# Last expert pair: hidden rows turned in two halves, and the previous pair's combines moved earlier among its products

A Trainium2 kernel in raw Bass, reviewed for correctness before it was run.

## The reference

~~~python
import numpy as np
import jax, jax.numpy as jnp
from jax import lax
D_MODEL = 2048
BATCH = 1
SEQ = 256
DEPTH = 1
CHUNK = 64
D_MIX = D_MODEL
D_A = D_MIX // 2
D_B = D_MIX // 4
D_C = D_MIX - D_A - D_B
CONV_A = 3
GMLP_BLOCK = 128
HEADS_B = 4
HEAD_DIM_B = D_B // HEADS_B
CONV_C = 31
D_IN = 3 * D_A + 2 * D_B + 2 * D_C
N_EXPERTS = 32
N_GROUPS = 8
EXPERTS_PER_GROUP = N_EXPERTS // N_GROUPS
TOP_K = 2
D_EXPERT = D_MODEL // 4
MOE_BLOCK = 256
LN_EPS = 1e-5
DEEPNORM_ALPHA = (2 * DEPTH) ** 0.25
DEEPNORM_BETA = (8 * DEPTH) ** -0.25
kernel_name = "hybrid_conv_gmlp_conformer_grouped_moe_deepnorm"
def layer_norm(x, g, b):
    xf = x.astype(jnp.float32)
    mu = jnp.mean(xf, axis=-1, keepdims=True)
    var = jnp.mean(jnp.square(xf - mu), axis=-1, keepdims=True)
    y = (xf - mu) * lax.rsqrt(var + LN_EPS) * g.astype(jnp.float32) + b.astype(jnp.float32)
    return y.astype(x.dtype)
def causal_dwconv(x, w):
    k, c = w.shape
    return lax.conv_general_dilated(
        x, w[:, None, :].astype(x.dtype), window_strides=(1,), padding=[(k - 1, 0)],
        dimension_numbers=("NWC", "WIO", "NWC"), feature_group_count=c)
def spatial_mask(dtype):
    pos = np.arange(GMLP_BLOCK) // CHUNK
    return jnp.asarray(pos[None, :] <= pos[:, None], dtype=dtype)
def hybrid_mixer(x, w_in, conv_a, gate_ws, gate_bs, ln_v_g, ln_v_b,
                 conv_c, conv_c_b, ln_c_g, ln_c_b, w_out):
    bsz, seq, _ = x.shape
    h = jnp.einsum("bsd,de->bse", x, w_in)
    cuts = [int(c) for c in np.cumsum([D_A, D_A, D_A, D_B, D_B, D_C])]
    b_gate, c_gate, xa, u, v, ca, cg = jnp.split(h, cuts, axis=-1)
    y_a = b_gate * causal_dwconv(c_gate * xa, conv_a)
    vn = layer_norm(v, ln_v_g, ln_v_b)
    vb = vn.reshape(bsz, seq // GMLP_BLOCK, GMLP_BLOCK, HEADS_B, HEAD_DIM_B)
    ws = gate_ws * spatial_mask(gate_ws.dtype)[None]
    z = jnp.einsum("hij,bnjhd->bnihd", ws, vb) + gate_bs.T[None, None, :, :, None]
    y_b = u * z.reshape(bsz, seq, D_B)
    glu = ca * jax.nn.sigmoid(cg)
    y_c = causal_dwconv(glu, conv_c) + conv_c_b
    y_c = jax.nn.silu(layer_norm(y_c, ln_c_g, ln_c_b))
    y = jnp.concatenate([y_a, y_b, y_c], axis=-1)
    return jnp.einsum("bse,ed->bsd", y, w_out)
def grouped_moe(x, w_router, b_router, w1, w3, w2):
    bsz, seq, d = x.shape
    xt = x.reshape(-1, d)
    t = xt.shape[0]
    s = jax.nn.sigmoid(jnp.einsum("td,de->te", xt.astype(jnp.float32),
                                  w_router.astype(jnp.float32)))
    sel = (s + b_router.astype(jnp.float32)).reshape(t, N_GROUPS, EXPERTS_PER_GROUP)
    group_score = lax.top_k(sel, TOP_K)[0].sum(-1)
    g_idx = jnp.argmax(group_score, axis=-1)
    cand = jnp.take_along_axis(sel, g_idx[:, None, None], axis=1)[:, 0]
    _, local = lax.top_k(cand, TOP_K)
    e_idx = g_idx[:, None] * EXPERTS_PER_GROUP + local
    s_sel = jnp.take_along_axis(s, e_idx, axis=1)
    gates = s_sel / jnp.sum(s_sel, axis=-1, keepdims=True)
    m = t * TOP_K
    flat_e = e_idx.reshape(m)
    flat_t = jnp.arange(m, dtype=jnp.int32) // TOP_K
    flat_g = gates.reshape(m)
    order = jnp.argsort(flat_e)
    se = flat_e[order]
    counts = jnp.bincount(flat_e, length=N_EXPERTS)
    padded = (counts + MOE_BLOCK - 1) // MOE_BLOCK * MOE_BLOCK
    pend = jnp.cumsum(padded)
    pstart = pend - padded
    start = jnp.cumsum(counts) - counts
    dest = pstart[se] + jnp.arange(m) - start[se]
    n_blocks = -(-m // MOE_BLOCK) + N_EXPERTS
    p = n_blocks * MOE_BLOCK
    slot_t = jnp.full((p,), t, jnp.int32).at[dest].set(flat_t[order])
    slot_g = jnp.zeros((p,), jnp.float32).at[dest].set(flat_g[order])
    blk_e = jnp.minimum(jnp.searchsorted(pend, jnp.arange(n_blocks) * MOE_BLOCK, side="right"),
                        N_EXPERTS - 1)
    x_pad = jnp.concatenate([xt, jnp.zeros((1, d), xt.dtype)], axis=0)
    def expert_block(args):
        tok, e = args
        xb = x_pad[tok]
        hb = jax.nn.silu(xb @ w1[e]) * (xb @ w3[e])
        return hb @ w2[e]
    y_slots = lax.map(expert_block, (slot_t.reshape(n_blocks, MOE_BLOCK), blk_e))
    y_slots = y_slots.reshape(p, d) * slot_g[:, None].astype(y_slots.dtype)
    y = jax.ops.segment_sum(y_slots, slot_t, num_segments=t + 1)[:t]
    return y.reshape(bsz, seq, d)
def setup_inputs(seed: int = 0) -> dict:
    key = jax.random.key(seed)
    ks = jax.random.split(key, 24)
    L, D, E, F = DEPTH, D_MODEL, N_EXPERTS, D_EXPERT
    nrm = lambda k, shape, scale: jax.random.normal(k, shape, jnp.float32) * scale
    return {
        "x": nrm(ks[0], (BATCH, SEQ, D), 1.0),
        "ln_in_g": 1.0 + nrm(ks[1], (D,), 0.02),
        "ln_in_b": nrm(ks[2], (D,), 0.02),
        "w_in": nrm(ks[3], (L, D, D_IN), D ** -0.5),
        "conv_a": nrm(ks[4], (L, CONV_A, D_A), CONV_A ** -0.5),
        "gate_ws": nrm(ks[5], (L, HEADS_B, GMLP_BLOCK, GMLP_BLOCK), GMLP_BLOCK ** -0.5),
        "gate_bs": 1.0 + nrm(ks[6], (L, HEADS_B, GMLP_BLOCK), 0.1),
        "ln_v_g": 1.0 + nrm(ks[7], (L, D_B), 0.02),
        "ln_v_b": nrm(ks[8], (L, D_B), 0.02),
        "conv_c": nrm(ks[9], (L, CONV_C, D_C), CONV_C ** -0.5),
        "conv_c_b": nrm(ks[10], (L, D_C), 0.02),
        "ln_c_g": 1.0 + nrm(ks[11], (L, D_C), 0.02),
        "ln_c_b": nrm(ks[12], (L, D_C), 0.02),
        "w_out": nrm(ks[13], (L, D_MIX, D), DEEPNORM_BETA * D_MIX ** -0.5),
        "ln1_g": 1.0 + nrm(ks[14], (L, D), 0.02),
        "ln1_b": nrm(ks[15], (L, D), 0.02),
        "w_router": nrm(ks[16], (D, E), D ** -0.5),
        "b_router": nrm(ks[17], (E,), 0.01),
        "w1": nrm(ks[18], (L, E, D, F), D ** -0.5),
        "w3": nrm(ks[19], (L, E, D, F), D ** -0.5),
        "w2": nrm(ks[20], (L, E, F, D), DEEPNORM_BETA * F ** -0.5),
        "ln2_g": 1.0 + nrm(ks[21], (L, D), 0.02),
        "ln2_b": nrm(ks[22], (L, D), 0.02),
    }
def reference(x, ln_in_g, ln_in_b, w_in, conv_a, gate_ws, gate_bs, ln_v_g, ln_v_b,
              conv_c, conv_c_b, ln_c_g, ln_c_b, w_out, ln1_g, ln1_b,
              w_router, b_router, w1, w3, w2, ln2_g, ln2_b):
    h = layer_norm(x, ln_in_g, ln_in_b)
    for l in range(DEPTH):
        mix = hybrid_mixer(h, w_in[l], conv_a[l], gate_ws[l], gate_bs[l], ln_v_g[l], ln_v_b[l],
                           conv_c[l], conv_c_b[l], ln_c_g[l], ln_c_b[l], w_out[l])
        h = layer_norm(DEEPNORM_ALPHA * h + mix, ln1_g[l], ln1_b[l])
        ffn = grouped_moe(h, w_router, b_router, w1[l], w3[l], w2[l])
        h = layer_norm(DEEPNORM_ALPHA * h + ffn, ln2_g[l], ln2_b[l])
    return h
_drawn_inputs = setup_inputs
def setup_inputs(seed=0):
    import zlib
    import numpy as np
    out = dict(_drawn_inputs(seed))
    spreads = {}
    factors = {'ln_v_g': 8.0,
     'ln_v_b': 14.447,
     'conv_c_b': 3.38,
     'ln_c_g': 13.762,
     'ln_c_b': 8.0,
     'ln2_g': 7.641,
     'ln2_b': 7.818}
    for name, (base, spread) in spreads.items():
        noise = np.random.default_rng([zlib.crc32(name.encode()), seed]).standard_normal(out[name].shape)
        drawn = base * np.exp(spread * noise) if base else spread * noise
        out[name] = __import__('jax').numpy.asarray(drawn.astype(out[name].dtype))
    for name, factor in factors.items():
        out[name] = (out[name] * factor).astype(out[name].dtype)
    return out
~~~

## The kernel before

This version passed the check below.

Parts that the change does not touch are left out, as marked.

~~~python
from contextlib import ExitStack
import concourse.bass as bass
from concourse import mybir
P = 128
F32 = mybir.dt.float32
F32R = mybir.dt.float32r
I32 = mybir.dt.int32
ALU = mybir.AluOpType
ACT = mybir.ActivationFunctionType
AX_X = mybir.AxisListType.X
EPS = 1e-5
ALPHA = 2.0 ** 0.25
FAR = 1e30
def hybrid_layer(nc, x, ln_in_g, ln_in_b, w_in, conv_a, gate_ws, gate_bs, ln_v_g, ln_v_b,
                 conv_c, conv_c_b, ln_c_g, ln_c_b, w_out, ln1_g, ln1_b, w_router, b_router,
                 w1, w3, w2, ln2_g, ln2_b, out):
    _, SEQ, D = x.shape
    TT = SEQ // P
    KT = D // P
    TAPS_A, D_A = conv_a.shape[1:]
    TAPS_C, D_C = conv_c.shape[1:]
    HEADS = gate_ws.shape[1]
    BLK = gate_ws.shape[2]
    D_B = ln_v_g.shape[1]
    E = w_router.shape[1]
    FE = w1.shape[3]
    FT = FE // P
    CW = 512
    CT = CW // P
    NG, GE = 8, 4
    CAP = 64
    BLOCKS = SEQ // CAP
    PAIRS = E // 2
    NC = D // CW
    N_IN = w_in.shape[2] // CW
    N_OUT = NC
    N_MIX = N_IN + N_OUT
    STEP_UNITS = 12
    SLOTS = 8
    TWO = 2
    HALF = KT // 2
    SPLIT_FILLS = 32
    COMBINED = (4, 2)
    EXTRA = SLOTS
    ROW_A = TAPS_C + 3
    ROWS = ROW_A + 2 * TAPS_A
    PAD_A, PAD_C = TAPS_A - 1, TAPS_C - 1
    assert TT == 2 and BLK == P and D_A == 2 * CW and D_B == D_C == CW and HEADS == CT
    assert TWO * STEP_UNITS % SLOTS == 0 and PAIRS % TWO == 0
    UNIT = 4
    UNITS = KT // UNIT
    U_LEN = UNIT * CW
    UNIT_FLOATS = 2 * U_LEN
    assert UNIT_FLOATS == HALF * CW == TT * D
    N_UNITS = N_MIX * UNITS
    SPLITS = 3
    PRODUCTS = ((0, 0), (0, 1), (1, 0))
    GROUPS = KT // 4
# ... lines 59 to 64 left out
    N_FIRST = 4
    assert len(in_cols) == N_IN
    with ExitStack() as ctx:
        def sb(name, shape, dt=F32):
            return ctx.enter_context(nc.sbuf_tensor(name, shape, dt))
        def sem(name):
            return ctx.enter_context(nc.semaphore(name))
# ... lines 72 to 83 left out
        psum = ctx.enter_context(nc.psum_tensor("psum", [P, 8, CW], F32))
# ... lines 85 to 156 left out
        gathered = area_c[:].rearrange("p k s -> p (k s)")[:, 0:KT * P].rearrange("p (k s) -> p k s", k=KT)
        hidden_t_2 = area_c[:].rearrange("p k s -> p (k s)")[:, KT * P:KT * P + CW].rearrange("p (f s) -> p f s", f=FT)
        one_hot_t_2 = nc.alloc_sbuf_tensor_at("one_hot_t_2", [P, TT, P], F32R, offset=c_at + 4 * (KT * P + CW))
        s_brt = sem("router_shift_loaded")
        s_rt, s_g2, s_gain = sem("router_weights_loaded"), sem("ln2_rows_loaded"), sem("gain_loaded")
# ... lines 162 to 171 left out
        loaded_again = [sem(f"expert_half_loaded_again{i}") for i in range(SLOTS)]
        s_wide, s_third, s_tail = ([sem(f"last_{name}_columns_loaded{f}") for f in range(FT)]
                                   for name in ("wide", "third", "fourth"))
        high_ready, low_ready = sem("high_ready"), sem("low_ready")
        in_high, in_low = sem("in_high_ready"), sem("in_low_ready")
        consts = sem("consts_ready")
        units_done = sem("units_done")
        experts_done = sem("expert_units_done")
        drained = [sem(f"psum_drained{i}") for i in range(3)]
        extra_ready, extra_drained = sem("extra_ready"), sem("extra_drained")
        dve_step = sem("dve_step")
        var_ready, root_ready = sem("var_ready"), sem("root_ready")
        scale_ready, normed, stats_done = sem("norm_scale_ready"), sem("normed"), sem("stats_done")
        h0_ready, vn_ready, conv_c_step = sem("h0_ready"), sem("vn_ready"), sem("conv_c_step")
        z_ready, z_used, y_b_done = sem("z_ready"), sem("z_used"), sem("y_b_done")
        c_mean, c_sq, c_var, c_varused, c_norm, yc_done = (
            sem(n) for n in ("c_mean_ready", "c_squares_ready", "c_var_ready", "c_var_used", "c_normed", "y_c_done"))
        conv_step = sem("conv_a_step")
        x1_ready, rows_scaled = sem("scaled_x1_ready"), sem("ln1_rows_scaled")
        rows_spread, first_sums, s_rows = sem("ln1_rows_spread"), sem("first_tile_sums"), sem("ln1_rows_loaded")
        tile0_done, part_ready, part_kept = sem("first_tile_products_done"), sem("logit_part_ready"), sem("logit_part_kept")
        normed_late = sem("second_half_normed")
        w_sums_ready, rows_summed, rows_kept = sem("w_sums_ready"), sem("rows_summed"), sem("rows_kept")
        r_turned, r_kept, logits_fixed = sem("sums_turned"), sem("sums_kept"), sem("logits_fixed")
        logits_ready, probs_ready, picks_ready, ranks_ready = (
            sem(n) for n in ("logits_ready", "probs_ready", "picks_ready", "ranks_ready"))
        flag_ready = sem("flag_ready")
        onehot_ready = sem("onehot_ready")
        slot_gates_ready, slot_gates_kept = sem("slot_gates_ready"), sem("slot_gates_kept")
        y_high_ready, gates_done = sem("y_high_ready"), sem("token_gates_ready")
        gather_ready, gather_drained = sem("gather_ready"), sem("gather_drained")
        silu_ready, hidden_ready = sem("silu_ready"), sem("hidden_ready")
        ht_ready, ht_drained = sem("hidden_t_ready"), sem("hidden_t_drained")
        gt_ready, gt_drained = sem("onehot_t_ready"), sem("onehot_t_drained")
        y_ready, y_drained = sem("y_ready"), sem("y_drained")
        comb_ready, comb_added = sem("combined_ready"), sem("combined_added")
        y_out, first_added = sem("y_out"), sem("last_combined_first_tile_added")
        def slot_of(m):
            assert m != EXTRA
            return m if m < EXTRA else (m - 1) % SLOTS
        LATE = STEP_UNITS * PAIRS - SLOTS - 2
        PRODUCTS_DONE = (STEP_UNITS - 1) * (PAIRS - 2) + 4 * UNITS + FT - 1
        def arrivals(m):
            return 16 * sum(2 if i < SPLIT_FILLS else 1
                            for i in range(m + 1) if i != EXTRA and slot_of(i) == slot_of(m))
        SPREAD_BANKS = (6, 4, 6, 0)
        def quarter_of(m, r):
            if m == EXTRA:
                return (flat_d[:, 0:D], area_c[:].rearrange("p k s -> p (k s)")[:, KT * P:KT * P + D])[r]
            return slots[slot_of(m)][:, r * D:(r + 1) * D]
        def chunk_psum(n):
            b = 2 * (n % 3)
            return psum[:, b:b + 2, :]
        def channel_psum(n):
            return chunk_psum(n).rearrange("p b (c s) -> p (b c) s", s=SEQ)
        def spread(row):
            return row.partition_broadcast(P)
        def group_of(g, t):
            half, r = divmod(g, 2)
            rows_of = area_a[:, t, half * D // 2:(half + 1) * D // 2].rearrange("p (s k) -> p k s", s=P)
            return (area_b[:, t, g * CW:(g + 1) * CW].rearrange("p (k s) -> p k s", k=UNIT),
                    rows_of[:, r * UNIT:(r + 1) * UNIT])
        block = ctx.enter_context(nc.Block())
        @block.sync
        def _(sp):
# ... lines 237 to 242 left out
            def half_matrix(j, pair):
                part, i = divmod(j, 2)
                return (w1, w3, w2)[part // 2][0, 2 * pair + i].rearrange("(h p r) d -> h p (r d)", h=2, p=P)[part % 2]
            def load_small():
                sp.dma_start(rows[0:TAPS_C, :], conv_c[0]).then_inc(s_small, 16)
# ... lines 248 to 307 left out
            N_HALVES = PAIRS * STEP_UNITS
# ... lines 309 to 316 left out
            LAST = N_HALVES - 2 * SLOTS
# ... lines 318 to 333 left out
            for j in range(0, UNITS, 2):
                last_unit_used(j)
                load_pair(LAST + SLOTS + j, UNITS + j, PAIRS - 1)
            def load_columns(m, at, i, f, first, end, signal):
                rows_of = w2[0, E - 2 + i].rearrange("(h p r) d -> h p r d", h=2, p=P)[f // 2][:, f % 2]
                width = (end - first) * CW
                sp.dma_start(slots[slot_of(m)][:, at * width:(at + 1) * width], rows_of[:, first * CW:end * CW]).then_inc(signal, 16)
            last_unit_used(SLOTS - 4)
            for f in range(FT):
# ... lines 343 to 402 left out
        CONSTS = 9
        @block.tensor
        def _(pe):
# ... lines 406 to 415 left out
            pe.wait_ge(s_ln, 16 * 2)
            pe.transpose(psum[:, 7, 0:2 * KT], ln_rows, ident[0:2 * KT, 0:2 * KT]).then_inc(ln_turned, 1)
            def keep_clock(n, bank):
                for _ in range(n):
# ... lines 420 to 482 left out
            pe.transpose(psum[:, 6, CT * ROWS:CT * ROWS + 2 * KT], ln_rows,
                         ident[0:2 * KT, 0:2 * KT]).then_inc(extra_ready, 1)
            pe.wait_ge(s_ws, 16)
            for h in range(HEADS):
# ... lines 487 to 583 left out
            def gather(it, b, g):
# ... lines 585 to 589 left out
                mm.then_inc(gather_ready, 1)
            def arrived(m):
                pair = (m // 2 * 2, m // 2 * 2 + 1)
                if m % 2 == 0:
# ... lines 594 to 601 left out
            def arrived_again(i2, n):
                fills = TWO * STEP_UNITS // SLOTS
                pair = (n // 2 * 2, n // 2 * 2 + 1)
                if n % 2 == 0:
                    for one in pair:
                        pe.wait_ge(loaded_again[one % SLOTS], 16 * fills * (i2 - PAIRS // TWO) + 16 * (one // SLOTS + 1))
                return [[slots[one % SLOTS][:, r * D:(r + 1) * D] for r in range(2)] for one in pair]
            def combine(it, c):
                if c == 0:
                    pe.wait_ge(gt_drained, it + 1)
                pe.wait_ge(y_drained, NC * it + max(c + 1, 2))
                if c >= 2:
# ... lines 614 to 619 left out
            def combine_apart(it, c):
                if c == 0:
                    pe.wait_ge(gt_drained, PAIRS)
                    pe.wait_ge(ht_drained, PAIRS)
                pe.wait_ge(y_drained, NC * it + c + 1)
                pe.wait_ge(comb_added, NC * it + c - 1)
# ... lines 626 to 630 left out
            def slot_gates(it, b):
# ... lines 632 to 636 left out
                mm.then_inc(slot_gates_ready, 1)
            def unit_products(it, s, halves_of, behind, first=False, units=range(2 * UNITS)):
                for j in units:
                    if j < UNITS:
# ... lines 641 to 649 left out
                    if j == 1:
                        if not first:
                            pe.wait_ge(gt_drained, it)
                        slot_gates(it, s)
                        if first:
# ... lines 655 to 661 left out
                    if behind and j in (3, 5):
                        combine(it - 1, j - 3)
                        combine(it - 1, j - 2)
            def turn_hidden(it, s):
                pe.wait_ge(hidden_ready, it + 1)
                for f in range(FT):
                    mm = pe.transpose(psum[:, 0, f * P:(f + 1) * P], hidden[:, f * P:(f + 1) * P], ident[:])
                mm.then_inc(ht_ready, 1)
                for t in range(TT):
                    mm = pe.transpose(psum[:, 1, t * P:(t + 1) * P], one_hot[:, s, t, :], ident[:])
                mm.then_inc(gt_ready, 1)
            def turn_between(it, s, first=False):
                pe.wait_ge(onehot_ready, it + 2)
                if not first:
# ... lines 676 to 678 left out
                gather(it + 1, 1 - s, 1)
                pe.wait_ge(ht_drained, it + 1)
            def hidden_rows(f, halves):
                w = [half[f % 2].rearrange("p (c d) -> p c d", c=NC) for half in halves]
                for c in range(NC):
                    for i in range(2):
                        mm = pe.matmul(psum[i * CAP:(i + 1) * CAP, 4 + c, :],
                                       hidden_t[:, f, i * CAP:(i + 1) * CAP], w[i][:, c, :],
                                       start=f == 0, stop=f == FT - 1)
                    if f == FT - 1:
                        mm.then_inc(y_ready, 1)
                if f < FT - 1:
                    mm.then_inc(experts_done, 1)
            def step(it, first=False):
                s = it % TWO
                unit_products(it, s, lambda j: arrived(STEP_UNITS * it + j), not first, first)
                turn_between(it, s, first)
                if first:
                    pe.wait_ge(x1_ready, NC - 1)
                for f in range(FT):
                    hidden_rows(f, arrived(STEP_UNITS * it + 2 * UNITS + f))
                    if first and f == 1:
                        pe.wait_ge(gt_drained, 1)
                        spread_rows(NC - 1)
                if first:
                    pe.wait_ge(x1_ready, NC)
            def step_again(i2, s):
                it = TWO * i2 + s
                pe.wait_ge(comb_added, NC * it)
                unit_products(it, s, lambda j: arrived_again(i2, STEP_UNITS * s + j), False)
                turn_between(it, s)
                for f in range(FT):
                    hidden_rows(f, arrived_again(i2, STEP_UNITS * s + 2 * UNITS + f))
                pe.wait_ge(gather_drained, 4 * (it + 1) + 2)
                for c in range(NC):
                    combine(it, c)
            def last_rows(f, c, halves, signal):
                pe.wait_ge(signal[f], 16 * 2)
                for i in range(2):
                    mm = pe.matmul(psum[i * CAP:(i + 1) * CAP, 4 + c, :], hidden_t_2[:, f, i * CAP:(i + 1) * CAP],
                                   halves[i], start=f == 0, stop=f == FT - 1)
                if f == FT - 1:
                    mm.then_inc(y_ready, 1)
                elif c == 0:
                    mm.then_inc(experts_done, 1)
            def last_two_steps():
                a, b = PAIRS - 2, PAIRS - 1
                start = STEP_UNITS * a
                unit_products(a, a % TWO, lambda j: arrived(start + j), True)
                turn_between(a, a % TWO)
                unit_products(b, b % TWO, lambda j: arrived(start + 2 * UNITS + j), False, units=range(UNITS))
                for f in range(FT):
                    hidden_rows(f, arrived(start + 3 * UNITS + f))
                for units in (range(UNITS, UNITS + 2), range(UNITS + 2, 2 * UNITS)):
                    unit_products(b, b % TWO, lambda j: arrived(start + 3 * UNITS + j), False, units=units)
                    combine(a, units[0] - UNITS)
                    combine(a, units[0] - UNITS + 1)
                turn_hidden(b, b % TWO)
                pe.wait_ge(ht_drained, PAIRS)
                wide = [slots[slot_of(STEP_UNITS * PAIRS - 4 + i)].rearrange("p (f c d) -> p f c d", f=FT, c=2) for i in range(2)]
                narrow = [slots[slot_of(STEP_UNITS * PAIRS - 4 + c)].rearrange("p (i f d) -> p i f d", i=2, f=FT) for c in range(2, NC)]
                pe.wait_ge(comb_added, NC * b - 1)
                for f in range(FT):
                    for c in range(2):
                        last_rows(f, c, [wide[i][:, f, c, :] for i in range(2)], s_wide)
                pe.wait_ge(y_drained, NC * b)
                for f in range(FT):
                    last_rows(f, 2, [narrow[0][:, i, f, :] for i in range(2)], s_third)
                    if f == 1:
                        combine_apart(b, 0)
                combine_apart(b, 1)
                for f in range(FT):
                    if f == FT - 1:
                        combine_apart(b, 2)
                    last_rows(f, 3, [narrow[1][:, i, f, :] for i in range(2)], s_tail)
                combine_apart(b, 3)
            pe.wait_ge(onehot_ready, 1)
            for g in range(2):
                pe.wait_ge(normed, 2 * TT + TT * (g + 1))
                gather(0, 0, g)
            for it in range(PAIRS - 2):
                step(it, it == 0)
            last_two_steps()
            pe.wait_ge(flag_ready, 1)
            more = pe.value_load(overflow[0:1, 0:1], min_val=0, max_val=1)
            with pe.If(more > 0):
                pe.wait_ge(onehot_ready, PAIRS + 1)
                pe.wait_ge(ht_drained, PAIRS)
                pe.wait_ge(gt_drained, PAIRS)
                pe.wait_ge(comb_added, NC * PAIRS)
                gather(PAIRS, 0, 0)
                gather(PAIRS, 0, 1)
                with pe.Fori(PAIRS // TWO, BLOCKS * PAIRS // TWO) as i2:
                    for s in range(TWO):
                        step_again(i2, s)
                pe.nop()
# ... lines 775 to 777 left out
        def _(act):
# ... lines 779 to 794 left out
            def high(u):
                act.wait_ge(raw_loaded[u % UNITS], 16 * (u // UNITS + 1))
                if u >= SPLITS:
                    act.wait_ge(units_done, u - SPLITS + 1)
                act.activation(w_high[u % SPLITS][:], raw_unit(u), ACT.Copy).then_inc(high_ready, 1)
            def input_plain(g):
                t, k = divmod(4 * g, KT)
                act.wait_ge(extra_ready, g + 1)
                for j in range(4):
                    ins = act.activation(area_d[:, k + j, t * P:(t + 1) * P], psum[:, g, j * P:(j + 1) * P],
                                         ACT.Identity, scale=ln_chan[:, 0, k + j:k + j + 1],
                                         bias=ln_chan[:, 1, k + j:k + j + 1])
                ins.then_inc(h_cm_ready[1], 1)
            def input_high(g):
                t, k = divmod(4 * g, KT)
                e, n = brought[g]
                act.wait_ge(h_cm_ready[e], n + 1)
                at = slice(k, k + 4), slice(t * P, (t + 1) * P)
                act.activation(in_part[0][:, at[0], at[1]], area_d[:, at[0], at[1]], ACT.Copy).then_inc(in_high, 1)
            root(1, slice(0, 1))
            normalise_tile(0)
            act.wait_ge(ln_turned, 1)
            act.activation(ln_chan[:, 0:2], psum[:, 7, 0:2 * KT].rearrange("p (r k) -> p r k", r=2),
                           ACT.Copy).then_inc(ln_chan_ready, 1)
            act.wait_ge(ln_chan_ready, 1)
            root(2, slice(1, 2))
# ... lines 821 to 835 left out
            def keep_small():
                act.wait_ge(extra_ready, TT * KT // 4 + 1)
                act.activation(chan[:], psum[:, 6, 0:CT * ROWS].rearrange("p (c r) -> p c r", c=CT),
                               ACT.Copy).then_inc(extra_drained, 1)
                act.activation(ln_chan[:, 2:4], psum[:, 6, CT * ROWS:CT * ROWS + 2 * KT].rearrange(
                    "p (r k) -> p r k", r=2), ACT.Copy).then_inc(extra_drained, 1)
                act.wait_ge(extra_ready, TT * KT // 4 + 2)
                wsp = psum[:, 7, :].rearrange("p (h i) -> p h i", h=HEADS)
                act.activation(ws_t[0:P // 2], wsp[0:P // 2], ACT.Copy)
                act.activation(ws_t[P // 2:P, :, BLK // 2:], wsp[P // 2:P, :, BLK // 2:],
                               ACT.Copy).then_inc(extra_drained, 1)
            def after_chunk(n):
                act.wait_ge(units_done, UNITS * (n + 1))
                if n == 0:
                    act.activation(plain, channel_psum(n), ACT.Copy).then_inc(drained[0], 1)
                elif n == 1:
                    act.activation(sigm, channel_psum(n), ACT.Sigmoid).then_inc(drained[1], 1)
                elif n == 3:
                    act.activation(u_cm, channel_psum(n), ACT.Copy).then_inc(drained[0], 1)
                elif n == 4 or n == 7:
                    if n == 4:
                        act.wait_ge(conv_c_step, CT)
                    else:
                        act.wait_ge(drained[2], 2)
                    act.activation(plain, channel_psum(n), ACT.Copy).then_inc(drained[1], 1)
            def silu_c():
                act.wait_ge(c_norm, 1)
# ... lines 863 to 866 left out
            def output_high(q):
# ... lines 868 to 876 left out
                rows_q = slice(4 * q, 4 * q + 4)
                act.activation(in_part[0][:, rows_q, :], area_d[:, rows_q, :], ACT.Copy).then_inc(in_high, 1)
            def keep_sums(c):
                for t in range(TT):
                    act.wait_ge(r_turned, TT * c + t + 1)
                    act.activation(area_d[:, CT * c:CT * (c + 1), t * P:(t + 1) * P],
                                   psum[:, 6 + t, :].rearrange("p (j s) -> p j s", j=CT),
                                   ACT.Copy).then_inc(r_kept, 1)
            for u in range(1, N_UNITS):
                if u >= SPLITS:
# ... lines 887 to 903 left out
                if u == UNITS * N_IN + 2:
                    act.wait_ge(rows_summed, 1)
                    act.activation(logit_rows, psum[:, 6, 0:2 * E].rearrange("p (r e) -> p r e", r=2),
                                   ACT.Copy).then_inc(rows_kept, 1)
                for c in range(2):
                    if u == UNITS * (N_IN + 2 + c):
# ... lines 910 to 915 left out
            act.wait_ge(part_ready, 1)
            act.activation(logit_part, psum[:, 4, 0:SEQ], ACT.Copy).then_inc(part_kept, 1)
            keep_sums(3)
            root(4, slice(0, TT))
# ... lines 920 to 925 left out
            def keep_gathered(it, groups):
                for g in groups:
                    act.wait_ge(gather_ready, 4 * it + g + 1)
                    for k in range(4 * g, 4 * g + 4):
                        ins = act.activation(gathered[:, k, :], psum[:, 2 + g % 2, k % 4 * P:(k % 4 + 1) * P],
                                             ACT.Identity, scale=gain[:, 0, k:k + 1], bias=gain[:, 1, k:k + 1])
                    ins.then_inc(gather_drained, 1)
            def keep_y_high(it, c, close=False):
                act.wait_ge(y_ready, NC * it + c + 1)
                if c >= 2 or close:
                    act.wait_ge(comb_ready, NC * it + c - 1)
                act.activation(y_high[:, c % 2, :], psum[:, 4 + c, :], ACT.Copy).then_inc(y_high_ready, 1)
            def keep_slot_gates(it):
                act.wait_ge(slot_gates_ready, it + 1)
                act.activation(slot_gate[0:CAP], psum[0:CAP, 3, 0:1], ACT.Copy)
                act.activation(slot_gate[CAP:P], psum[CAP:P, 3, 1:2], ACT.Copy).then_inc(slot_gates_kept, 1)
            def keep_turned(it, hidden_to, one_hot_to):
                act.wait_ge(ht_ready, it + 1)
                act.activation(hidden_to, psum[:, 0, :].rearrange("p (f s) -> p f s", f=FT),
                               ACT.Copy).then_inc(ht_drained, 1)
                act.wait_ge(gt_ready, it + 1)
                act.activation(one_hot_to[:], psum[:, 1, 0:TT * P].rearrange("p (t s) -> p t s", t=TT),
                               ACT.Copy).then_inc(gt_drained, 1)
            def step(it, behind):
                if behind:
                    keep_y_high(it - 1, 0)
                    keep_y_high(it - 1, 1)
                keep_slot_gates(it)
                keep_gathered(it, (2, 3))
                if behind:
                    keep_y_high(it - 1, 2)
                    keep_y_high(it - 1, 3)
                act.wait_ge(experts_done, (STEP_UNITS - 1) * it + UNITS)
                act.activation(silu_h, psum[:, 0, :], ACT.Silu).then_inc(silu_ready, 1)
                keep_gathered(it + 1, (0,))
                keep_turned(it, hidden_t, one_hot_t)
                keep_gathered(it + 1, (1,))
            def last_step():
                it = PAIRS - 1
                keep_slot_gates(it)
                keep_gathered(it, (2, 3))
                act.wait_ge(experts_done, (STEP_UNITS - 1) * (it - 1) + 3 * UNITS)
                act.activation(silu_h, psum[:, 0, :], ACT.Silu).then_inc(silu_ready, 1)
                for c in range(NC):
                    keep_y_high(it - 1, c)
                keep_turned(it, hidden_t_2, one_hot_t_2)
                for c in range(NC):
                    keep_y_high(it, c, True)
            act.wait_ge(s_gain, 16 * 2)
            keep_gathered(0, (0, 1))
            for it in range(PAIRS - 1):
                step(it, it > 0)
            last_step()
            act.wait_ge(flag_ready, 1)
            more = act.value_load(overflow[0:1, 0:1], min_val=0, max_val=1)
            with act.If(more > 0):
                keep_gathered(PAIRS, (0, 1))
                with act.Fori(PAIRS, BLOCKS * PAIRS) as it:
                    step(it, False)
                    for c in range(NC):
                        keep_y_high(it, c)
                act.nop()
            with act.Else():
                act.nop()
            root(5, slice(0, TT))
        @block.vector
        def _(dve):
            v = nc.vector
            steps = [0]
            def link(ins):
                steps[0] += 1
                ins.then_inc(dve_step, 1)
                dve.wait_ge(dve_step, steps[0])
            def variance(t):
                v.tensor_scalar(rstd[:, t, 0], mv[:, t, 1], EPS, None, ALU.add).then_inc(var_ready, 1)
            def inverse_root(n, t):
# ... lines 1002 to 1029 left out
            def input_plain(g):
                t, k = divmod(4 * g, KT)
                dve.wait_ge(extra_ready, g + 1)
                for j in range(4):
                    ins = v.tensor_scalar(area_d[:, k + j, t * P:(t + 1) * P],
                                          psum[:, g, j * P:(j + 1) * P], ln_chan[:, 0, k + j:k + j + 1],
                                          ln_chan[:, 1, k + j:k + j + 1], ALU.mult, ALU.add)
                ins.then_inc(h_cm_ready[0], 1)
            def low(u):
                dve.wait_ge(high_ready, u + 1)
# ... lines 1040 to 1058 left out
            def conv_c_taps(first, end):
                for k in range(first, end):
                    for c in range(CT):
# ... lines 1062 to 1068 left out
                        else:
                            ins = v.scalar_tensor_tensor(out=yc[:, c, :], in0=src, scalar=tap, in1=yc[:, c, :],
                                                         op0=ALU.mult, op1=ALU.add)
                        ins.then_inc(conv_c_step, 1)
            v_ps = chunk_psum(2)
            def v_statistics():
# ... lines 1075 to 1125 left out
            def conv_a_taps(a, begin, end):
                first = CT * TAPS_A * a
                for k in range(begin, end):
                    for c in range(CT):
# ... lines 1130 to 1135 left out
                        else:
                            ins = v.scalar_tensor_tensor(out=work[:, c, :], in0=src, scalar=tap, in1=work[:, c, :],
                                                         op0=ALU.mult, op1=ALU.add)
                        ins.then_inc(conv_step, 1)
            def gate_a(a):
                n = N_FIRST + 3 * a + 2
# ... lines 1142 to 1243 left out
            dve.wait_ge(scale_ready, TT * 2)
            def t2(ap):
                return ap.rearrange("p (t e) -> p t e", t=TT)
            def g4(ap):
                return ap.rearrange("p (g e) -> p g e", e=GE)
            probs, sel, picks, wins, small = (rt[:, n, :] for n in (0, 1, 5, 6, 7))
# ... lines 1250 to 1255 left out
            for t in range(TT):
# ... lines 1257 to 1259 left out
                if t < TT - 1:
                    link(ins)
            ins.then_inc(logits_fixed, 1)
            link(v.tensor_scalar(scale1[:], rstd[:, :, 2], 1.0, None, ALU.mult))
            dve.wait_ge(probs_ready, 1)
# ... lines 1265 to 1268 left out
            NGT = TT * NG
# ... lines 1270 to 1292 left out
            def place(it, b):
                now = rank[:, :, bass.ds(2 * it, 2)].unsqueeze(3).to_broadcast([P, TT, 2, CAP])
                v.tensor_tensor(one_hot[:, b].rearrange("p t (i s) -> p t i s", i=2),
                                slot_no[:].rearrange("p (t i) s -> p t i s", t=TT), now,
                                ALU.is_equal).then_inc(onehot_ready, 1)
# ... lines 1298 to 1308 left out
            link(v.tensor_reduce(best[:, 0:1], psum[:, 1, 2 * E:3 * E], AX_X, ALU.max))
            link(v.tensor_tensor(small, probs, picks, ALU.mult))
            v.tensor_scalar(overflow[:], best[:, 0:1], float(CAP), None, ALU.is_gt).then_inc(flag_ready, 1)
            dve.wait_ge(flag_ready, 1)
            link(v.tensor_reduce(best, t2(small), AX_X, ALU.add))
            link(v.reciprocal(best, best))
            for b in range(BLOCKS + 1):
                ins = v.tensor_tensor(gate[:, :, b * E:(b + 1) * E], t2(small),
                                      best.unsqueeze(2).to_broadcast([P, TT, E]), ALU.mult)
            ins.then_inc(gates_done, 1)
            for b in range(1, BLOCKS + 1):
                link(v.tensor_scalar(rank[:, :, b * E:(b + 1) * E], rank[:, :, 0:E], -1.0 * CAP * b, None, ALU.add))
            def place_ahead(it, s, behind):
                if behind:
                    dve.wait_ge(gt_ready, it)
                place(it + 1, 1 - s)
            def hide(it, last=False):
                dve.wait_ge(silu_ready, it + 1)
                dve.wait_ge(slot_gates_kept, it + 1)
                if last:
                    dve.wait_ge(experts_done, PRODUCTS_DONE)
                else:
                    dve.wait_ge(experts_done, (STEP_UNITS - 1) * it + 2 * UNITS)
                for h in range(2):
                    cols = slice(h * CW // 2, (h + 1) * CW // 2)
                    ins = v.scalar_tensor_tensor(out=hidden[:, cols].rearrange("p (r n) -> p n r", r=2),
                                                 in0=silu_h[:, cols].rearrange("p (n r) -> p n r", r=2),
                                                 scalar=slot_gate[:],
                                                 in1=psum[:, 1, cols].rearrange("p (n r) -> p n r", r=2),
                                                 op0=ALU.mult, op1=ALU.mult)
                ins.then_inc(hidden_ready, 1)
            def keep_y_low(it, c):
                dve.wait_ge(y_high_ready, NC * it + c + 1)
                v.tensor_tensor(y_low[:, c % 2, :], psum[:, 4 + c, :], y_high[:, c % 2, :].bitcast(F32),
                                ALU.subtract).then_inc(y_drained, 1)
            def add_combined(it, c, at, done=False):
                dve.wait_ge(comb_ready, NC * it + c + 1)
                cols = slice(c * CW, (c + 1) * CW)
                v.tensor_tensor(area_a[:, 0, cols], area_a[:, 0, cols], psum[:, at, :], ALU.add)
                v.tensor_tensor(area_a[:, 1, cols], area_a[:, 1, cols], psum[:, at + 1, :],
                                ALU.add).then_inc(comb_added, 1)
                if done:
                    dve.wait_ge(comb_added, NC * it + c + 1)
                    v.bn_stats(stats[:, 0, c, :], area_a[:, 0, cols])
                    v.bn_stats(stats[:, 1, c, :], area_a[:, 1, cols]).then_inc(stats_done, 1)
            def add_last(c):
                dve.wait_ge(comb_ready, NC * (PAIRS - 1) + c + 1)
                cols = slice(c * CW, (c + 1) * CW)
                for t in range(TT):
                    v.tensor_tensor(area_a[:, t, cols], area_a[:, t, cols], psum[:, 2 * (c % 2) + t, :],
                                    ALU.add).then_inc(comb_added if t == TT - 1 else first_added, 1)
            def last_statistics(c, t):
                cols = slice(c * CW, (c + 1) * CW)
                if t == 0:
                    dve.wait_ge(first_added, c + 1)
                    v.bn_stats(stats[:, 0, c, :], area_a[:, 0, cols])
                else:
                    dve.wait_ge(comb_added, NC * (PAIRS - 1) + c + 1)
                    v.bn_stats(stats[:, 1, c, :], area_a[:, 1, cols]).then_inc(stats_done, 1)
            def last_two_columns():
                last_statistics(1, 0)
# ... lines 1370 to 1384 left out
            def scaled_x1(c):
# ... lines 1386 to 1394 left out
                for t in range(TT):
                    ins = v.scalar_tensor_tensor(out=area_a[:, t, cols], in0=area_a[:, t, cols],
                                                 scalar=scale1[:, t:t + 1], in1=psum[:, b + 1, :],
                                                 op0=ALU.mult, op1=ALU.add)
                ins.then_inc(x1_ready, 1)
            for it in range(PAIRS):
                if it < PAIRS - 1:
# ... lines 1402 to 1428 left out
            with dve.If(more > 0):
                last_two_columns()
                dve.wait_ge(gt_ready, PAIRS)
                place(PAIRS, 0)
                with dve.Fori(PAIRS // TWO, BLOCKS * PAIRS // TWO) as i2:
# ... lines 1434 to 1455 left out
_INS = ["x", "ln_in_g", "ln_in_b", "w_in", "conv_a", "gate_ws", "gate_bs", "ln_v_g", "ln_v_b", "conv_c",
        "conv_c_b", "ln_c_g", "ln_c_b", "w_out", "ln1_g", "ln1_b", "w_router", "b_router", "w1", "w3", "w2",
        "ln2_g", "ln2_b"]
def kernel(**inputs):
# ... lines 1460 to 1465 left out
    for name in _INS:
        a = _np.ascontiguousarray(inputs[name])
        arrays[f"in_{name}_dram"] = a
        args.append(nc.dram_tensor(f"in_{name}_dram", a.shape, _mybir.dt.from_np(a.dtype), kind="ExternalInput").ap())
    shape = inputs["x"].shape
    args.append(nc.dram_tensor("out_0_dram", shape, _mybir.dt.float32, kind="ExternalOutput").ap())
# ... lines 1472 to 1475 left out
~~~

## The change

The tail of the expert loop is shortened. The final pair's hidden rows are gated, transposed and copied out of PSUM in two halves, so that PE can turn the first half while DVE gates the second, and the `w2` products can start on the first half. The previous pair's combines are issued one product unit earlier, so that no combine stands between the last unit and the transposes. The `half_hidden`, `half_turned` and `half_kept` semaphores carry the new handoffs.

~~~diff
--- before.py
+++ after.py
@@ -200,8 +200,9 @@
         slot_gates_ready, slot_gates_kept = sem("slot_gates_ready"), sem("slot_gates_kept")
         y_high_ready, gates_done = sem("y_high_ready"), sem("token_gates_ready")
         gather_ready, gather_drained = sem("gather_ready"), sem("gather_drained")
         silu_ready, hidden_ready = sem("silu_ready"), sem("hidden_ready")
+        half_hidden, half_turned, half_kept = sem("last_hidden_half"), sem("last_half_turned"), sem("last_half_kept")
         ht_ready, ht_drained = sem("hidden_t_ready"), sem("hidden_t_drained")
         gt_ready, gt_drained = sem("onehot_t_ready"), sem("onehot_t_drained")
         y_ready, y_drained = sem("y_ready"), sem("y_drained")
         comb_ready, comb_added = sem("combined_ready"), sem("combined_added")
@@ -728,18 +729,33 @@
                 turn_between(a, a % TWO)
                 unit_products(b, b % TWO, lambda j: arrived(start + 2 * UNITS + j), False, units=range(UNITS))
                 for f in range(FT):
                     hidden_rows(f, arrived(start + 3 * UNITS + f))
-                for units in (range(UNITS, UNITS + 2), range(UNITS + 2, 2 * UNITS)):
-                    unit_products(b, b % TWO, lambda j: arrived(start + 3 * UNITS + j), False, units=units)
-                    combine(a, units[0] - UNITS)
-                    combine(a, units[0] - UNITS + 1)
-                turn_hidden(b, b % TWO)
-                pe.wait_ge(ht_drained, PAIRS)
+                for j in range(UNITS, 2 * UNITS):
+                    unit_products(b, b % TWO, lambda j: arrived(start + 3 * UNITS + j), False, units=(j,))
+                    if j % 2 == 0:
+                        combine(a, j - UNITS)
+                        combine(a, j - UNITS + 1)
+                pe.wait_ge(half_hidden, 1)
+                for f in range(FT // 2):
+                    mm = pe.transpose(psum[:, 0, f * P:(f + 1) * P], hidden[:, f * P:(f + 1) * P], ident[:])
+                mm.then_inc(half_turned, 1)
+                pe.wait_ge(hidden_ready, PAIRS)
+                for f in range(FT // 2):
+                    at = (FT // 2 + f) * P
+                    mm = pe.transpose(psum[:, 1, f * P:(f + 1) * P], hidden[:, at:at + P], ident[:])
+                mm.then_inc(ht_ready, 1)
+                for t in range(TT):
+                    at = (FT // 2 + t) * P
+                    mm = pe.transpose(psum[:, 1, at:at + P], one_hot[:, b % TWO, t, :], ident[:])
+                mm.then_inc(gt_ready, 1)
+                pe.wait_ge(half_kept, 1)
                 wide = [slots[slot_of(STEP_UNITS * PAIRS - 4 + i)].rearrange("p (f c d) -> p f c d", f=FT, c=2) for i in range(2)]
                 narrow = [slots[slot_of(STEP_UNITS * PAIRS - 4 + c)].rearrange("p (i f d) -> p i f d", i=2, f=FT) for c in range(2, NC)]
                 pe.wait_ge(comb_added, NC * b - 1)
                 for f in range(FT):
+                    if f == FT // 2:
+                        pe.wait_ge(ht_drained, PAIRS)
                     for c in range(2):
                         last_rows(f, c, [wide[i][:, f, c, :] for i in range(2)], s_wide)
                 pe.wait_ge(y_drained, NC * b)
                 for f in range(FT):
@@ -967,9 +983,17 @@
                 act.wait_ge(experts_done, (STEP_UNITS - 1) * (it - 1) + 3 * UNITS)
                 act.activation(silu_h, psum[:, 0, :], ACT.Silu).then_inc(silu_ready, 1)
                 for c in range(NC):
                     keep_y_high(it - 1, c)
-                keep_turned(it, hidden_t_2, one_hot_t_2)
+                def halves(ap):
+                    return ap.rearrange("p (f s) -> p f s", s=P)
+                act.wait_ge(half_turned, 1)
+                act.activation(hidden_t_2[:, 0:FT // 2], halves(psum[:, 0, 0:FT // 2 * P]), ACT.Copy).then_inc(half_kept, 1)
+                act.wait_ge(ht_ready, PAIRS)
+                act.activation(hidden_t_2[:, FT // 2:FT], halves(psum[:, 1, 0:FT // 2 * P]),
+                               ACT.Copy).then_inc(ht_drained, 1)
+                act.wait_ge(gt_ready, PAIRS)
+                act.activation(one_hot_t_2[:], halves(psum[:, 1, FT // 2 * P:]), ACT.Copy).then_inc(gt_drained, 1)
                 for c in range(NC):
                     keep_y_high(it, c, True)
             act.wait_ge(s_gain, 16 * 2)
             keep_gathered(0, (0, 1))
@@ -1335,8 +1359,10 @@
                                                  in0=silu_h[:, cols].rearrange("p (n r) -> p n r", r=2),
                                                  scalar=slot_gate[:],
                                                  in1=psum[:, 1, cols].rearrange("p (n r) -> p n r", r=2),
                                                  op0=ALU.mult, op1=ALU.mult)
+                    if last and h == 0:
+                        ins.then_inc(half_hidden, 1)
                 ins.then_inc(hidden_ready, 1)
             def keep_y_low(it, c):
                 dve.wait_ge(y_high_ready, NC * it + c + 1)
                 v.tensor_tensor(y_low[:, c % 2, :], psum[:, 4 + c, :], y_high[:, c % 2, :].bitcast(F32),
~~~

## The check

The check is the build for the chip, then a run in the instruction-level simulator with its race detector on. The run must end, and the outputs must be finite and agree with the reference within bounds. The ways it can end:

A. it passes
B. a data race: two accesses to the same memory (SBUF, PSUM or DRAM) that nothing orders, a PSUM bank conflict among them
C. a semaphore race: a wait that different increments can meet, or an increment or clear that is not ordered with a wait and can change what the wait sees
D. deadlock or hang: instructions wait on each other for ever, whether the build finds the cycle, the simulator stops, or the run times out
E. NaN or inf turns up in an output or on the way
F. wrong values: finite, but they differ from the reference by more than the check allows
G. a read of memory that was never written or still holds another tile's data, or an access out of bounds
H. the build refuses the kernel: no space, an operand or instruction that the hardware rules do not allow, or a check of the builder such as low-precision accumulation
I. the chip stops the program with an error

## The review, before the run

Sizes: FT = 4, P = 128, UNITS = 4, PAIRS = 16, NC = 4, a = 14, b = 15.

**Split of `hidden`.** `hide` with h = 0 writes columns 0:256, which are blocks f = 0 and 1. The first PE loop reads exactly those after `pe.wait_ge(half_hidden, 1)`. DVE meanwhile writes columns 256:512, so the two are disjoint. The second loop reads `at = (FT // 2 + f) * P` after `hidden_ready` reaches 16. Each DVE instruction carries one increment, and the `last` flag keeps `half_hidden` at one. Safe.

**Bank 0.** Silu read it earlier, and `hide` waits for `silu_ready`, so `half_hidden` covers that read. PE then writes the first-half transposes. ACT reads them after `half_turned`, while PE has moved on to bank 1. The next writer is `combine_apart(b, 0)`, after `half_kept` and the `PAIRS` waits. Safe.

**Bank 1.** DVE reads the `w3` products from it in both halves of `hide`, and PE writes only after `hidden_ready` reaches 16. Then PE does three things:
- It transposes hidden blocks 2 and 3 into columns 0:256 and signals `mm.then_inc(ht_ready, 1)`.
- With no wait, it transposes the one-hot tiles into columns 256:512: `mm = pe.transpose(psum[:, 1, at:at + P], one_hot[...], ident[:])`.
- It signals `gt_ready`.

ACT does `act.wait_ge(ht_ready, PAIRS)` and at once reads `halves(psum[:, 1, 0:FT // 2 * P])`. Nothing orders this read against the two one-hot transposes. The columns differ, but the bank and all four partition quadrants are the same. The Trainium skill's PSUM page says a TensorE write and a ScalarE read of one bank and quadrant collide even at disjoint columns, and that guarding must be by bank.

The old `turn_hidden` put hidden in bank 0 and one-hot in bank 1, so its early `ht_ready` was harmless. Here `ht_ready` opens the bank while PE still has two writes to make to it. PE runs straight on, and ACT is at or near this wait, so an overlap in time is also likely. ACT could wait for `gt_ready` first, or the one-hot tiles could go to another bank. This place deserves the least trust.

**Moved combines.** The order is now unit 4, combines 0 and 1, units 5 and 6, combines 2 and 3, unit 7. The semaphore waits inside `combine` remain. `keep_y_high(a, 2)` needs combine 0, which PE issues before it needs the drain of c = 2.

One risk is that combine 3 now precedes unit 7, while `hide(last)` waits for unit 7. If the omitted DVE loop put `hide` before the add that frees combine 3's banks, the wait would be circular. Ordinary steps already place all four combines before units 6 and 7, so a DVE order that follows them is safe.

**Counts.** `PRODUCTS_DONE` = 11·14 + 16 + 3 = 173. PE gives 154 + 8 + 4 + 3 + 4 = 173 by unit 7. `ht_ready`, `gt_ready`, `ht_drained`, `gt_drained` and `hidden_ready` each still end at 16, so the overflow branch sees its old totals.

**`arrived` in single units.** Units 4 and 6 map to even m (184 and 186) and wait. Units 5 and 7 use the second quarters of the same pairs and wait for them on `second_rows`. The lambda's `j` is its own parameter. Safe.

**`hidden_t_2`.** Products with f = 0 and 1 follow `half_kept`. Products with f = 2 and 3 follow `pe.wait_ge(ht_drained, PAIRS)`. `one_hot_t_2` is read only after `gt_drained`. Safe.

**Banks 4 and 5.** `pe.wait_ge(comb_added, NC * b - 1)` still stands before `last_rows`. Safe.

**Shapes and numerics.** Each 256-column slice becomes [128, 2, 128], which matches `hidden_t_2[:, 0:2]`, `[:, 2:4]` and `one_hot_t_2`. The transposes do not accumulate, so sharing a bank does not disturb their values through the written-bits. The arithmetic is unchanged. Three more semaphores are unlikely to exhaust the supply.

Chances: A 17%, B 73%, C 1%, D 5%, E 0.5%, F 1.5%, G 0.5%, H 1%, I 0.5%.

Forecast: B.

## The result

The version failed with a data race.

~~~text
PsumBankConflict: PSUM bank conflict (core 0): Activation READ(psum) and the earlier PE WRITE(psum) both use PSUM bank 1, partitions 0-31, and nothing orders them: the earlier instruction is PE instruction #4725 and engine Activation is only synchronized with PE instructions through #4723. Two engines may not access one 2048-byte PSUM bank within the same 32-partition quadrant at the same time, reads included and whether or not their bytes overlap (here partitions 0-127 on PE and 0-127 on Activation): the bank is one single-ported RAM per partition and the hardware does not arbitrate. On trn2 the NEFF runs to completion and NRT reports TRAINIUM_NC_ERROR_TYPE_PSUM_COLLISION (NRT_EXEC_COMPLETED_WITH_ERR, code 1004), a colliding read can return corrupted data and a colliding Activation or DVE write is mostly dropped; measured for every pairing of a PE write, an Activation read or write and a DVE read or write in one block, clean across quadrants and across banks. Order the two with a semaphore wait, or put them on different banks. (neuron-cc's scheduler fences such pairs, in a pass concourse does not run; Tile serializes the accesses to each PSUM bank.)
Prior Instruction I-6234 :  PE Matmult out=[dt.float32@psum_set+896:[[4096, 128], [1, 128]]] in=[dt.float32@ident_set:[[128, 128], [1, 128]], dt.float32@one_hot_set+384:[[512, 128], [1, 128]]] start_tensor_calc=True stop_tensor_calc=True is_transpose=True tile_size=(128, 128) tile_position=(0, 0)  update:S[onehot_t_ready]++1
Current Instruction I-7695 : ACT Activation wait:S[hidden_t_ready]>=16 out=[dt.float32@area_c_set+2304:[[4096, 128], [1, 256]]] in=[dt.float32@psum_set+512:[[4096, 128], [1, 256]], 0, 1, 0] func=ActivationFunctionType.Copy  update:S[hidden_t_drained]++1
~~~

## The repair

A later version passed the same check. Against the failing version:

~~~diff
--- before.py
+++ after.py
@@ -724,36 +724,37 @@
                     mm.then_inc(experts_done, 1)
             def last_two_steps():
                 a, b = PAIRS - 2, PAIRS - 1
                 start = STEP_UNITS * a
                 unit_products(a, a % TWO, lambda j: arrived(start + j), True)
                 turn_between(a, a % TWO)
                 unit_products(b, b % TWO, lambda j: arrived(start + 2 * UNITS + j), False, units=range(UNITS))
                 for f in range(FT):
                     hidden_rows(f, arrived(start + 3 * UNITS + f))
+                pe.wait_ge(silu_ready, PAIRS)
+                for t in range(TT):
+                    mm = pe.transpose(psum[:, 0, t * P:(t + 1) * P], one_hot[:, b % TWO, t, :], ident[:])
+                mm.then_inc(gt_ready, 1)
                 for j in range(UNITS, 2 * UNITS):
                     unit_products(b, b % TWO, lambda j: arrived(start + 3 * UNITS + j), False, units=(j,))
                     if j % 2 == 0:
                         combine(a, j - UNITS)
                         combine(a, j - UNITS + 1)
                 pe.wait_ge(half_hidden, 1)
+                pe.wait_ge(gt_drained, PAIRS)
                 for f in range(FT // 2):
                     mm = pe.transpose(psum[:, 0, f * P:(f + 1) * P], hidden[:, f * P:(f + 1) * P], ident[:])
                 mm.then_inc(half_turned, 1)
                 pe.wait_ge(hidden_ready, PAIRS)
                 for f in range(FT // 2):
                     at = (FT // 2 + f) * P
                     mm = pe.transpose(psum[:, 1, f * P:(f + 1) * P], hidden[:, at:at + P], ident[:])
                 mm.then_inc(ht_ready, 1)
-                for t in range(TT):
-                    at = (FT // 2 + t) * P
-                    mm = pe.transpose(psum[:, 1, at:at + P], one_hot[:, b % TWO, t, :], ident[:])
-                mm.then_inc(gt_ready, 1)
                 pe.wait_ge(half_kept, 1)
                 wide = [slots[slot_of(STEP_UNITS * PAIRS - 4 + i)].rearrange("p (f c d) -> p f c d", f=FT, c=2) for i in range(2)]
                 narrow = [slots[slot_of(STEP_UNITS * PAIRS - 4 + c)].rearrange("p (i f d) -> p i f d", i=2, f=FT) for c in range(2, NC)]
                 pe.wait_ge(comb_added, NC * b - 1)
                 for f in range(FT):
                     if f == FT // 2:
                         pe.wait_ge(ht_drained, PAIRS)
                     for c in range(2):
                         last_rows(f, c, [wide[i][:, f, c, :] for i in range(2)], s_wide)
@@ -976,29 +977,30 @@
                 keep_gathered(it + 1, (0,))
                 keep_turned(it, hidden_t, one_hot_t)
                 keep_gathered(it + 1, (1,))
             def last_step():
                 it = PAIRS - 1
                 keep_slot_gates(it)
                 keep_gathered(it, (2, 3))
                 act.wait_ge(experts_done, (STEP_UNITS - 1) * (it - 1) + 3 * UNITS)
                 act.activation(silu_h, psum[:, 0, :], ACT.Silu).then_inc(silu_ready, 1)
+                def halves(ap):
+                    return ap.rearrange("p (f s) -> p f s", s=P)
                 for c in range(NC):
                     keep_y_high(it - 1, c)
-                def halves(ap):
-                    return ap.rearrange("p (f s) -> p f s", s=P)
+                    if c == 1:
+                        act.wait_ge(gt_ready, PAIRS)
+                        act.activation(one_hot_t_2[:], halves(psum[:, 0, 0:TT * P]), ACT.Copy).then_inc(gt_drained, 1)
                 act.wait_ge(half_turned, 1)
                 act.activation(hidden_t_2[:, 0:FT // 2], halves(psum[:, 0, 0:FT // 2 * P]), ACT.Copy).then_inc(half_kept, 1)
                 act.wait_ge(ht_ready, PAIRS)
                 act.activation(hidden_t_2[:, FT // 2:FT], halves(psum[:, 1, 0:FT // 2 * P]),
                                ACT.Copy).then_inc(ht_drained, 1)
-                act.wait_ge(gt_ready, PAIRS)
-                act.activation(one_hot_t_2[:], halves(psum[:, 1, FT // 2 * P:]), ACT.Copy).then_inc(gt_drained, 1)
                 for c in range(NC):
                     keep_y_high(it, c, True)
             act.wait_ge(s_gain, 16 * 2)
             keep_gathered(0, (0, 1))
             for it in range(PAIRS - 1):
                 step(it, it > 0)
             last_step()
             act.wait_ge(flag_ready, 1)
             more = act.value_load(overflow[0:1, 0:1], min_val=0, max_val=1)
~~~

## Which parts matter

Each of these was run through the same check:

- the repair without its part at lines 739 to 739 (from `for f in range(FT // 2):`) of the failing version: passed the check
- only the part of the repair at lines 739 to 739 (from `for f in range(FT // 2):`) of the failing version: deadlocked ("DeadlockException: Deadlock detected! / simulate(): machine quiescent with 29 timeline(s) still parked — deadlock: /   core 0 I-6229: parked on DeviceAcquire { device: Engine { engine: PE, component: WAIT_STAGE }, role: OTHER, parts: DeviceParts { mask: 65535, mode: 0 } }")
- only the part of the repair at lines 747 to 750 (from `for t in range(TT):`) of the failing version: deadlocked ("DeadlockException: Deadlock detected! / simulate(): machine quiescent with 15 timeline(s) still parked — deadlock: /   core 0 I-6269: parked on SemWait { wait: SyncWait { sync_type: semaphore, id: 219, ant_name: Some("onehot_t_drained"), wait_mode: sem_ge_imm, wait_value: Some(16), wait_reg: None }, receive_overhead_ns: 12 }")
- only the part of the repair at lines 985 to 988 (from `for c in range(NC):`) of the failing version: deadlocked ("DeadlockException: Deadlock detected! / simulate(): machine quiescent with 8 timeline(s) still parked — deadlock: /   core 0 I-6207: parked on SemWait { wait: SyncWait { sync_type: semaphore, id: 221, ant_name: Some("y_drained"), wait_mode: sem_ge_imm, wait_value: Some(59), wait_reg: None }, receive_overhead_ns: 12 }")
- the repair without its part at lines 733 to 733 (from `for j in range(UNITS, 2 * UNITS):`) of the failing version: deadlocked ("DeadlockException: Deadlock detected! / simulate(): machine quiescent with 8 timeline(s) still parked — deadlock: /   core 0 I-6207: parked on SemWait { wait: SyncWait { sync_type: semaphore, id: 221, ant_name: Some("y_drained"), wait_mode: sem_ge_imm, wait_value: Some(59), wait_reg: None }, receive_overhead_ns: 12 }")
- the repair without its part at lines 985 to 988 (from `for c in range(NC):`) of the failing version: deadlocked ("DeadlockException: Deadlock detected! / simulate(): machine quiescent with 24 timeline(s) still parked — deadlock: /   core 0 I-6232: parked on DeviceAcquire { device: Engine { engine: PE, component: WAIT_STAGE }, role: OTHER, parts: DeviceParts { mask: 65535, mode: 0 } }")

## Why

**The fault.** The new tail puts two things with two different signals into PSUM bank 1. PE transposes hidden blocks 2 and 3 into columns 0:256 and signals `mm.then_inc(ht_ready, 1)`. With no wait between, it transposes the one-hot tiles into columns 256:512 with `mm = pe.transpose(psum[:, 1, at:at + P], one_hot[:, b % TWO, t, :], ident[:])`. ACT does `act.wait_ge(ht_ready, PAIRS)` and reads `halves(psum[:, 1, 0:FT // 2 * P])`. It waits for `gt_ready` only afterwards.

**The message.** The PE write is at `psum_set+896`. Bank 1 starts at 512, so the column is 384, which is `at = (FT // 2 + t) * P` for t = 1. Its source `one_hot_set+384` is 256 for slot 1 plus 128 for t = 1, and it updates `onehot_t_ready`. The read starts at `psum_set+512` and goes to `area_c_set+2304`, which is 2048 + 2·128, block 2 of `hidden_t_2`. ACT is ordered through #4723. At one instruction per transpose, that is the one carrying `ht_ready`, and #4724 and #4725 are the one-hot transposes. The columns are disjoint, but bank and quadrants are the same.

**What removes it.** Four parts of the repair move the one-hot work out of bank 1:
- PE transposes one-hot into bank 0 before the unit loop, after `pe.wait_ge(silu_ready, PAIRS)`, since Silu reads that bank.
- The loop that wrote one-hot into bank 1 is deleted.
- ACT copies one-hot from bank 0 after `keep_y_high` for c = 1.
- ACT's old copy from bank 1 is deleted.

After `ht_ready`, PE has no write left for bank 1 until `combine_apart(b, 0)` has waited on `ht_drained`. This is a cure, since the conflicting accesses no longer share the bank unordered.

**The extra wait.** `pe.wait_ge(gt_drained, PAIRS)` before the half-hidden transposes is not needed: without it the check passed. PE's earlier `combine(a, 2)` waits for `y_drained` 4·14 + 3 = 59. That needs ACT's `keep_y_high` for c = 2, which follows the one-hot copy in ACT's program. The move of `def halves` is only placement.

**The deadlocks.** These show that the moved pieces belong together.
- *Only the wait:* PE waits for `gt_drained` 16 before its later one-hot transposes. ACT's copy waits for the `gt_ready` they would give. The message names only PE's wait stage, so this is read from the code.
- *Only the deleted PE loop:* `gt_ready` never reaches 16, so ACT never drains. PE stands at `onehot_t_drained` 16, the wait in `combine_apart(b, 0)`. An increment is missing.
- *Only ACT's new copy:* in PE order `combine(a, 2)` comes before the one-hot transposes, and in ACT order the `gt_ready` wait comes before `keep_y_high` for c = 2. PE waits for `y_drained` 59 while ACT waits for `gt_ready`.
- *Without PE's early transposes:* PE has the same wait at 59, and nothing gives the sixteenth `gt_ready`.
- *Without ACT's new copy:* the old copy is gone too, so by the code PE stops at the added wait on `gt_drained`. The message names only the wait stage.

**Not settled.** A smaller repair would put `act.wait_ge(gt_ready, PAIRS)` before ACT's read of hidden blocks 2 and 3. PE has no wait between `ht_ready` and `gt_ready`, so the code shows no cycle. Not run. Whether the accesses really overlapped in time is not shown. Deleting ACT's old copy was not run as a part on its own.

## On a chip

Yes, if the two overlap in time: the Trainium skill's PSUM page reports that a TensorE write beside a ScalarE read of one bank and quadrant raises `PSUM_COLLISION` even at disjoint columns, the run ends with status 1004, and the read can return wrong data, here in `hidden_t_2`. Nothing orders the accesses and PE issues the one-hot transposes right behind the signal, but the actual overlap on a chip was not run.

## The review in hindsight

The review chose the right letter and the right place. The deciding step was to follow bank 1 past the semaphore: "Here `ht_ready` opens the bank while PE still has two writes to make to it." It compared this with the old `turn_hidden`, where hidden and one-hot sat in different banks and the early signal was harmless. It judged by bank and quadrant rather than by columns.

Of the two remedies it offered, the repair took the other bank; the wait on `gt_ready` was not run.

One claim goes further than its support: "an overlap in time is also likely". No timing was worked out. The forecast did not need it, because the missing order is enough for the detector.

Its acceptance of the moved combines holds: the repaired version keeps them and passed.

## What to carry to other kernels

When a change packs the results of two signals into one PSUM bank, check that no consumer reads the bank on the first signal while the producer still has writes to make to that bank; disjoint columns do not help, since the Trainium skill's PSUM page asks for guarding by bank and quadrant. A signal that was safe because each result had its own bank must be checked again when the banks are merged. When a handoff is moved earlier, move the producer's write, the consumer's wait and the old copies together: most of the partial moves run here deadlocked. Before adding a wait, see whether an existing chain of semaphores already gives that order, as it did for `gt_drained`.
